# A change to a kernel

A Trainium2 kernel in raw Bass. Each change is traced through the code before it is run; then its result is given, and at the end why.

## The inputs

From the reference program:

~~~python
D_MODEL = 1024
BATCH = 1
SEQ = 512
DEPTH = 2
DEC_BATCH = 8
DEC_SEQ = 8
PAST_LEN = 2048
PAGE_SIZE = 128
N_EVEN = (DEPTH + 1) // 2
N_ODD = DEPTH // 2
ALPHA = (2 * DEPTH) ** 0.25
BETA = (8 * DEPTH) ** -0.25
LN_EPS = 1e-5
RMS_EPS = 1e-6
F32 = jnp.float32
A_WIDTH = D_MODEL // 2
POOL_WINDOWS = (2, 4, 8, 16)
A_GROUPS = len(POOL_WINDOWS)
A_GROUP_DIM = A_WIDTH // A_GROUPS
POOL_BUF = max(POOL_WINDOWS) - 1
B_WIDTH = D_MODEL // 2
B_HEADS = 4
B_HEAD_DIM = B_WIDTH // B_HEADS
CHUNK = 128
EVEN_IN = A_WIDTH + 2 * B_WIDTH
C_WIDTH = D_MODEL // 2
C_HEAD_DIM = 64
C_HEADS = C_WIDTH // C_HEAD_DIM
C_DECAY_LORA = 64
C_ICLR_LORA = 64
C_GATE_LORA = 128
C_COLS = 3 * C_WIDTH + C_DECAY_LORA + C_ICLR_LORA + C_GATE_LORA
RWKV_GN_EPS = 64e-5
D_HEADS = 8
D_NOPE = 64
D_ROPE = 32
D_VDIM = 64
Q_LORA = 256
KV_LORA = 128
D_WIDTH = D_HEADS * D_VDIM
D_COLS = Q_LORA + KV_LORA + D_ROPE
ODD_IN = C_COLS + D_COLS
MLA_SCALE = (D_NOPE + D_ROPE) ** -0.5
ROPE_BASE = 10000.0
~~~

The reference program's inputs, by name, type and shape:

~~~text
x_prompt: float32 [1, 512, 1024]
x_sample: float32 [8, 8, 1024]
state_pool_buf: float32 [1, 8, 15, 512]
state_rwkv: float32 [1, 8, 8, 64, 64]
state_shift: float32 [1, 8, 1, 1792]
cache_ckv: float32 [1, 160, 128, 128]
cache_kpe: float32 [1, 160, 128, 32]
page_table: int32 [8, 16]
ln_g: float32 [2, 2, 1024]
ln_b: float32 [2, 2, 1024]
w_in_even: float32 [1, 1024, 1536]
pool_w: float32 [1, 4, 128, 128]
pool_scale: float32 [1, 512]
sgu_ln_g: float32 [1, 512]
sgu_ln_b: float32 [1, 512]
sgu_w: float32 [1, 4, 128, 128]
sgu_b: float32 [1, 4, 128]
w_out_even: float32 [1, 1024, 1024]
w_in_odd: float32 [1, 1024, 2208]
rwkv_mu: float32 [1, 1792]
rwkv_w0: float32 [1, 512]
rwkv_w2: float32 [1, 64, 512]
rwkv_a0: float32 [1, 512]
rwkv_a2: float32 [1, 64, 512]
rwkv_g2: float32 [1, 128, 512]
rwkv_kk: float32 [1, 512]
rwkv_ka: float32 [1, 512]
rwkv_rk: float32 [1, 512]
rwkv_gn_g: float32 [1, 512]
rwkv_gn_b: float32 [1, 512]
mla_gq: float32 [1, 256]
mla_gkv: float32 [1, 128]
mla_wuq: float32 [1, 256, 768]
mla_wuk: float32 [1, 8, 128, 64]
mla_wuv: float32 [1, 8, 128, 64]
w_out_odd: float32 [1, 1024, 1024]
w_router: float32 [1024, 16]
router_bias: float32 [16]
w_gate: float32 [2, 16, 1024, 256]
w_up: float32 [2, 16, 1024, 256]
w_down: float32 [2, 16, 256, 1024]
~~~

## The kernel

This version passes the check below. Parts that the changes do not touch are left out, as marked.

~~~python
from contextlib import ExitStack
import numpy as np
import concourse.bass as bass
from concourse import mybir
ALU = mybir.AluOpType
ACT = mybir.ActivationFunctionType
AX = mybir.AxisListType
F32 = mybir.dt.float32
P = 128
D_MODEL = 1024
KC = D_MODEL // P
SEQ = 512
DEC_B, DEC_T = 8, 8
NS = DEC_B * DEC_T
T = SEQ + NS
ROWS = [P] * (SEQ // P) + [NS]
NT = len(ROWS)
# ... lines 18 to 34 left out
MLA_SCALE = (D_NOPE + D_ROPE) ** -0.5
# ... lines 36 to 38 left out
N_EXP, EPG, NG = 16, 4, 4
# ... lines 40 to 50 left out
    at = 0
# ... lines 52 to 101 left out
    half = D_ROPE // 2
# ... lines 103 to 113 left out
LAYERS = 2
# ... lines 115 to 126 left out
def prompt_pieces(t):
    before = lambda *names: [(name, t - 1, 0) for name in names] if t > 0 else []
    after = lambda *names: halves(t + 1, *names)
    return ((halves(t, "bA", "M", "kA", "N2", "M2") if t == 0 else [])
            + before("S0") + [("tokV", t, 0), ("tokA", t, 0)] + halves(t, "NX", "M4") + before("S1")
            + halves(t, "M8", "X2") + before("yS") + halves(t, "X3") + [("tokB", t, 0)] + halves(t, "G2V")
            + before("mean") + halves(t, "Y") + [("tokK", t, 0)] + before("square") + halves(t, "HT") + after("bA")
            + halves(t, "Z1") + before("var") + after("M") + halves(t, "Z2") + before("inv0", "inv1") + after("kA")
            + halves(t, "TT") + before("inv2", "inv3") + after("N2") + halves(t, "UW") + before("scale", "gate")
            + after("M2") + halves(t, "EQ", "UV"))
def sample_pieces(t):
    before = lambda *names: [(name, t - 1, 0) for name in names]
    return (before("S0") + [("tokV", t, 0), ("tokA", t, 0)] + halves(t, "X1", "M4") + before("S1")
            + [("tokB", t, 0), ("tokK", t, 0)] + before("yS") + halves(t, "X2") + before("mean") + halves(t, "G2V")
            + before("square") + halves(t, "UW") + before("var") + [("WT", t, 0)] + before("inv0", "inv1") + [("EQ", t, 0)]
            + before("inv2", "inv3") + [("pT", t, 0)] + before("scale", "gate")
            + [("pt", t, 0), ("UV", t, 0), ("mean", t, 0), ("select", t, 0), ("square", t, 0), ("up", t, 0), ("up", t, 1),
               ("var", t, 0), ("up", t, 2), ("up", t, 3)]
            + [(name, t, 0) for name in ("inv0", "inv1", "inv2", "inv3", "scale", "gate")])
# ... lines 146 to 149 left out
def attention_pieces():
# ... lines 151 to 171 left out
    return out + [("Sb", last), ("Eb", last), ("1.o", 0), ("Tb", last), ("1.p", 0), ("stats", 0), ("Ob", last), ("scale", 0),
                  ("1.o", 1), ("oT", last), ("affine", 0), ("1.p", 1), ("ydS", 0)]
# ... lines 174 to 182 left out
PREPARE_JOBS = {"c": 2, "decay": 1, "iclr": 2, "norm": 2, "dT": 1, "bonus": 2, "cum": 1}
PREPARE = ([("c", 0), ("rms", 0), ("c", 1), ("ranks", 0), ("rope", 0), ("c", 2), ("iclr", 0), ("iclr", 1), ("decay", 0),
            ("latents", 0), ("c", 3), ("iclr", 2), ("iclr", 3), ("decay", 1), ("decay", 2), ("dT", 0), ("dT", 1), ("dT", 2),
            ("c", 4), ("dT", 3), ("dT", 4), ("decay", 3), ("decay", 4), ("key", 0), ("c", 5), ("key", 1), ("c", 6),
            ("norm", 0), ("key", 2), ("c", 7), ("norm", 1), ("key", 3), ("c", 8), ("norm", 2), ("bon", 0), ("bon", 1),
            ("c", 9), ("norm", 3), ("cum", 0), ("bon", 2), ("c", 10), ("cum", 2), ("bon", 3), ("cum", 1),
# ... lines 189 to 191 left out
for layer in range(LAYERS):
# ... lines 193 to 201 left out
    else:
        for tile in range(NT):
            reserve(f"xT{tile}", 2)
# ... lines 205 to 207 left out
        for name, at in PREPARE:
            if name in PREPARE_JOBS:
                reserve(f"{name}{at}", PREPARE_JOBS[name])
        for name, tile, half in RECURRENCE:
            if name not in OFF_PE:
                reserve(f"{name}{tile}.{half}")
        for name, at in ATTENTION:
# ... lines 215 to 224 left out
LAST_E = N_EXP - 1
# ... lines 226 to 228 left out
for e in range(N_EXP + 1):
    steps = [(e + 1, "T0"), (e + 1, "T1")] + ([(LAST_E, "G0"), (LAST_E, "G1")] if e == 1 else []) + [(e - 1, "HT")]
    outputs = [(e - 1, "D0"), (e - 1, "D1")]
    for at, kind in steps + (outputs + [(e, "GU")] if e == LAST_E else [(e, "GU")] + outputs):
# ... lines 233 to 239 left out
def rec(name, tile, half=0):
# ... lines 241 to 243 left out
NYS = 3
# ... lines 245 to 255 left out
for layer in range(LAYERS):
# ... lines 257 to 276 left out
    at, out = 0, {}
# ... lines 278 to 289 left out
        at, n = spec[name]
        out[:a.shape[0], at:at + n] = np.asarray(a).reshape(a.shape[0], n)
    return out
def lay_out(i):
# ... lines 294 to 317 left out
    xs = f("x_sample").reshape(NS, D_MODEL)
    xp = f("x_prompt")[0]
    x = np.zeros((P, NT, D_MODEL), np.float32)
    x[:, 0:4] = xp.reshape(4, P, D_MODEL).transpose(1, 0, 2)
    x[0:NS, 4] = xs
    xT = np.concatenate([xp, xs]).T.reshape(KC, P, T).transpose(1, 0, 2)
    xT = np.concatenate([xT[:, :, P * t:P * t + ROWS[t]].reshape(P, -1) for t in range(NT)], 1)
# ... lines 325 to 353 left out
    return {
        "const": CONST, "stream": stream, "x": x.reshape(P, -1), "xT": xT, "even": even, "buf": buf,
# ... lines 356 to 359 left out
OUTS = {"x": (P, NT * D_MODEL), "pool_p": (P, HB * POOL_BUF), "pool_s": (P, HB * DEC_B * POOL_BUF),
        "sgu": (NS, 512), "state_p": (P, 4 * HD), "state_s": (P, 4 * DEC_B * HD), "shift": (P, CT * 9),
        "ckv": (P, NT * KV_LORA), "kpe": (P, NT * D_ROPE)}
def lay_back(o):
    x = o["x"].reshape(P, NT, D_MODEL)
# ... lines 365 to 375 left out
def program(nc, A, outs):
    ctx = ExitStack()
    with ctx:
        def sb(name, cols, rows=P):
            return ctx.enter_context(nc.sbuf_tensor(name, [rows, cols], F32))
        def sem(name):
            return ctx.enter_context(nc.semaphore(name))
        banks = [ctx.enter_context(nc.psum_tensor(f"bank{b}", [P, 512], F32)) for b in range(NBANK)]
        const = sb("const", CONST.shape[1])
        x_t = sb("x", NT * D_MODEL)
        acc_t = sb("acc", NT * D_MODEL)
        xT_t = sb("xT", KC * T)
        cat_t = sb("cat", KC * T)
        ring = sb("ring", NSLOT * SLOT)
        lnp = sb("lnp", 2 * D_MODEL)
        stat = sb("stat", 512)
        router = sb("router", (KC + 1) * N_EXP)
        WORK = 16450
        work = sb("work", WORK)
        def view(t, at, *shape):
            n = int(np.prod(shape))
            v = t[:, at:at + n]
            names = "abcd"[:len(shape)]
            if len(shape) > 1:
                v = v.rearrange(f"p ({' '.join(names)}) -> p {' '.join(names)}", **dict(zip(names, shape)))
            return v
        x = view(x_t, 0, NT, D_MODEL)
        acc = view(acc_t, 0, NT, D_MODEL)
        xT = view(xT_t, 0, KC, T)
        cat = view(cat_t, 0, KC, T)
# ... lines 406 to 411 left out
        bn6 = view(stat, 0, NT, 2, 6)
        mv = view(stat, 64, NT, 2)
        rstd = view(stat, 80, NT)
        nmr = view(stat, 88, NT)
# ... lines 416 to 430 left out
        ln_var = sem("ln_var")
        ln_std = sem("ln_std")
# ... lines 433 to 443 left out
        counted = sem("counted")
        logits_ready = sem("logits_ready")
        scores_ready = sem("scores_ready")
# ... lines 447 to 461 stand in the diff
        table_loaded = sem("table_loaded")
        mla_loaded = sem("mla_loaded")
        keys_loaded = [sem(f"keys_loaded{i}") for i in range(NPGB)]
# ... lines 465 to 494 left out
        def bank(n, *shape):
            b = banks[n % NBANK]
            if not shape:
                return b[:, :]
            m = int(np.prod(shape))
            names = "abcd"[:len(shape)]
            v = b[:, 0:m]
            if len(shape) > 1:
                v = v.rearrange(f"p ({' '.join(names)}) -> p {' '.join(names)}", **dict(zip(names, shape)))
            return v
# ... lines 505 to 511 left out
        def give(ins, n):
            ins.then_inc(emptied[n % NBANK], 1)
# ... lines 514 to 593 left out
        row = view(work, o + 2 * NT, NT, 2)
        gate2 = view(work, o + 4 * NT, NT, 2)
        total = view(work, o + 6 * NT, N_EXP)
        o += 6 * NT + N_EXP
# ... lines 598 to 605 stand in the diff
        yS = view(work, o, NYS, D_MODEL)
        o += NYS * D_MODEL
        hgS = view(work, o, D_EXP)
        hS = view(work, o + D_EXP, 2, D_EXP)
# ... lines 610 to 612 left out
        spare = [t[:, SLOT * i:SLOT * i + SLOT] for t in (cat_t, xT_t, work) for i in range(2)]
        tail_t = sb("tail", P + NS)
        gate_at = [view(cat_t, 4 * D_MODEL + P * tile, P) for tile in range(NT - 1)] + [view(tail_t, 0, P)]
        gate_by = [view(work, 4 * D_MODEL + P * tile, P) for tile in range(NT - 1)] + [view(tail_t, P, NS)]
        zero = work[:, WORK - D_MODEL - 16:WORK - 16]
# ... lines 618 to 623 stand in the diff
        o += RW_W
        stateS = view(work, o, 4, DEC_B, HD)
        o += 4 * DEC_B * HD
        assert o <= 2 * NPG * P + 512 + NH * NS, o
# ... lines 628 to 640 left out
        states = view(cat_t, 4 * T, 2 * (NT - 1) + 1, 4, HD)
        stateP = states[:, 2 * (NT - 1)]
        dec = view(stat, 128, 4, 2 * 4)
        decS = view(stat, 160, 4, DEC_B)
        ss = view(stat, 192, NT, 2)
        srs = view(stat, 202, NT, 2)
        okac = view(stat, 212, 4)
        shout = view(stat, 216, CT, 9)
        gn_eps = view(stat, 342, 1)
        kk_eps = view(stat, 343, 1)
        kappa = view(acc_t, 0, 4, T)
        beta = view(acc_t, 4 * T + 512, 4, T)
        pc = view(cat_t, 4 * T, 2, 1 + SEQ + DEC_B * (1 + DEC_T))
        PCW = 1 + SEQ + DEC_B * (1 + DEC_T)
        pd = view(acc_t, 0, NT, D_COLS)
        kp4 = view(cat_t, 4 * T + 2 * PCW, NT, 4, D_ROPE)
# ... lines 657 to 735 left out
        peak = view(stat, 350, 8)
        rsum = view(stat, 358, 4)
        rinv = view(stat, 362, 4)
        off = view(stat, 366, 1)
        max5 = view(stat, 368, 4, 5)
        sum5 = view(stat, 388, 5)
        rinvS = view(stat, 394, 1)
        peakS = view(stat, 396, 1)
        ofpair = lambda n: bank(n, 2, NH, DEC_T)
        table = ctx.enter_context(nc.sbuf_tensor("table", [1, DEC_B * NPG], mybir.dt.int32))
        by_batch = nc.dram_tensor("by_batch", [DEC_B, P, 2, KEYS_W], F32).ap()
# ... lines 747 to 753 left out
        def _(sp):
# ... lines 755 to 762 left out
            def load_xT(tile):
                sp.dma_start(xT[:, :, tok(tile)], A["xT"][:, KC * P * tile:KC * P * tile + KC * ROWS[tile]]
# ... lines 765 to 767 left out
            while n < len(BLOCKS):
# ... lines 769 to 776 left out
                if key == ("scratch", 0):
                    sp.wait_ge(table_loaded, 16)
                    for b in range(DEC_B):
                        for i in range(NPG):
                            page = sp.value_load(table[0:1, b * NPG + i:b * NPG + i + 1], min_val=0,
                                                 max_val=A["pages"].shape[0] - 1)
                            sp.dma_start(by_batch[b, :, :, P * i:P * i + P],
                                         A["pages"][bass.ds(page, 1), :, :].rearrange("o p (w n) -> (o p) w n", w=2))\
                                .then_inc(batch_gathered[b], 16)
                            g, at = i // 4, NPG * P + P * (i % 4)
                            sp.dma_start(by_batch[b, D_ROPE * g:D_ROPE * g + D_ROPE, 0, at:at + P],
                                         A["pages_kpe"][bass.ds(page, 1), :, :].rearrange("o r n -> (o r) n"))\
                                .then_inc(batch_gathered[b], 16)
                if key[0] in ("w_gu", "w_down") and n - NSLOT >= FIRST_EXPERT_BLOCK[key[1]]:
# ... lines 791 to 799 left out
                    with sp.Else():
# ... lines 801 to 811 left out
                            skipped = sum(1 for m in range(first + used, first + DENSE - 2 * NT) if m % NBANK == b)
                            sp.sem_inc(filled[b], skipped)
                            sp.sem_inc(emptied[b], skipped)
# ... lines 815 to 821 stand in the diff
                load(n, BLOCKS[n - NSLOT][1] if n >= NSLOT else None)
                n += 1
        @block.gpsimd
        def _(pool):
# ... lines 826 to 832 stand in the diff
                        pool.wait_ge(rows_ready, layer + 1)
                    r = ROWS[tile]
                    for k in range(2):
# ... lines 836 to 858 stand in the diff
                    r = ROWS[tile]
                    d = of_tile[tile % 2]
                    for half in range(2):
# ... lines 862 to 909 left out
            pool.dma_start(bufT, A["buf"].rearrange("p (g b r) -> p g b r", g=HB, b=DEC_B)).then_inc(buf_loaded, 16)
            ln_params(0)
            for m in range(4):
# ... lines 913 to 919 stand in the diff
            pool.wait_ge(vn_ready, NT)
            store(pool, outs["sgu"], vn[0:NS, NT - 1, :])
            pool.dma_start(wr, A["wr"].rearrange("p (c e) -> p c e", c=KC)).then_inc(router_loaded, 16)
# ... lines 923 to 968 left out
            for tile in range(NT):
                pool.wait_ge(ln_done, (2 * LAYERS - 1) * NT + tile + 1)
                store(pool, outs["x"][:, D_MODEL * tile:D_MODEL * tile + D_MODEL], x[:, tile, :])
# ... lines 972 to 974 left out
        def _(pe):
            def turn_x(name, norm, tile):
                r = ROWS[tile]
                pe.wait_ge(ln_done, NT * norm + tile + 1)
# ... lines 979 to 993 left out
            def mixture(layer):
                L = f"{layer}."
                def router_logits(tile):
# ... lines 997 to 1001 left out
                    for k in range(KC):
                        i = pe.matmul(bank(n)[0:ROWS[tile], 0:N_EXP], xT[:, k, tok(tile)], wr[:, k, :],
# ... lines 1004 to 1032 left out
            def own_tokens(layer):
                def turn_rows(e):
                    pe.wait_ge(xg_loaded[layer][e % NXG], 16 * (e // NXG + 1))
                    for g in range(2):
                        n = ejob(layer, e, f"T{g}")
                        claim(pe, n)
                        for k in range(4):
                            i = pe.transpose(bank(n, 4, P)[:, k, :], xg[:, e % NXG, P * (4 * g + k):P * (4 * g + k + 1)], ident)
# ... lines 1041 to 1059 left out
                def output(e):
                    sparse_weights(pe, layer, 3 * e + 2)
                    landed(pe, ejob(layer, e, "HT"), 1)
                    for half in range(2):
                        n = ejob(layer, e, f"D{half}")
                        claim(pe, n)
                        for k in range(2):
                            i = pe.matmul(bank(n), hTS[:, e % 2, k, :],
                                          sparse_slot(layer, 3 * e + 2, 2, D_MODEL)[:, k, 512 * half:512 * half + 512],
                                          start=(k == 0), stop=(k == 1))
                        done(i, n)
                def turn_gates():
                    pe.wait_ge(last_gates, layer + 1)
                    for g, tiles in enumerate((range(NT - 1), (NT - 1,))):
                        n = ejob(layer, LAST_E, f"G{g}")
# ... lines 1075 to 1080 left out
                def last_output(tile):
                    r = ROWS[tile]
                    for half in range(2):
                        n = last_job_of(layer, tile, half)
                        claim(pe, n)
                        done(pe.matmul(bank(n)[0:r, :], gate_by[tile], yS[:, LAST_E % NYS, 512 * half:512 * half + 512],
                                       start=True, stop=True), n)
                turn_rows(0)
                for e in range(N_EXP + 1):
# ... lines 1090 to 1095 left out
                    if e == LAST_E:
# ... lines 1097 to 1099 left out
                    if e > 0 and e != LAST_E:
                        output(e - 1)
                landed(pe, ejob(layer, LAST_E, "G0"), 2)
                landed(pe, ejob(layer, LAST_E, "D0"), 2)
                for tile in range(NT):
                    last_output(tile)
            def every_expert(layer):
# ... lines 1107 to 1109 left out
                for e in range(N_EXP):
                    w = [weights(pe, ("w_gu", layer, e, q)) for q in range(2)]
                    for m in range(2):
                        for s, (a, nn) in enumerate(SPLITS):
                            for u in range(2):
                                n = job(f"{L}e{e}", 4 * m + 2 * s + u)
                                claim(pe, n)
                                for k in range(KC):
                                    at = D_EXP * u + P * m
                                    i = pe.matmul(bank(n)[:, 0:nn], slot(w[k // 4], 4, 512)[:, k % 4, at:at + P],
                                                  xT[:, k, a:a + nn], start=(k == 0), stop=(k == KC - 1))
# ... lines 1121 to 1123 left out
                    for half in range(2):
                        for tile in range(NT):
                            n = job(f"{L}e{e}", 8 + NT * half + tile)
                            claim(pe, n)
                            for k in range(2):
                                i = pe.matmul(bank(n)[0:ROWS[tile], :], hT[:, e % 2, k, tok(tile)],
                                              slot(w, 2, D_MODEL)[:, k, 512 * half:512 * half + 512],
                                              start=(k == 0), stop=(k == 1))
                            done(i, n)
            def au_tile(m):
                w = weights(pe, ("ein", m // 2))
                for s, (a, nn) in enumerate(HALVES):
                    n = au_job(m, s)
                    claim(pe, n)
                    for k in range(KC):
                        i = pe.matmul(bank(n)[:, 0:nn], slot(w, KC, 256)[:, k, P * (m % 2):P * (m % 2) + P],
                                      xT[:, k, a:a + nn], start=(k == 0), stop=(k == KC - 1))
# ... lines 1141 to 1147 left out
            for tile in range(NT):
# ... lines 1149 to 1151 left out
                for q in range(2):
                    w = weights(pe, ("ein", 4 + q))
                    for k in range(4 * q, 4 * q + 4):
                        i = pe.matmul(bank(n)[0:ROWS[tile], :], xT[:, k, tok(tile)], slot(w, 4, 512)[:, k % 4, :],
# ... lines 1156 to 1178 left out
            def odd():
                def latent_rows(tile):
                    w = [weights(pe, ("oin", 7 + q)) for q in range(2)]
                    n = job(f"dtok{tile}")
                    landed(pe, job(f"xT{tile}"), 2)
                    claim(pe, n)
                    for k in range(KC):
                        i = pe.matmul(bank(n)[0:ROWS[tile], 0:D_COLS], xT[:, k, tok(tile)],
                                      slot(w[k // 4], 4, 512)[:, k % 4, 0:D_COLS], start=(k == 0), stop=(k == KC - 1))
                    done(i, n)
                for tile in range(NT):
                    turn_x(f"xT{tile}", 1, tile)
# ... lines 1191 to 1201 left out
            def prepare(name, at):
                n = job(f"{name}{at}")
                if name == "c":
                    m = C_ORDER[at]
                    w = weights(pe, ("oin", m // 2))
                    for s, (a, nn) in enumerate(HALVES):
                        claim(pe, n + s)
                        for k in range(KC):
                            i = pe.matmul(bank(n + s)[:, 0:nn], slot(w, KC, 256)[:, k, P * (m % 2):P * (m % 2) + P],
                                          xT[:, k, a:a + nn], start=(k == 0), stop=(k == KC - 1))
# ... lines 1212 to 1222 left out
                elif name == "norm":
# ... lines 1224 to 1254 left out
            def recurrence(name, tile, half):
# ... lines 1256 to 1394 left out
                elif name == "yS":
# ... lines 1396 to 1404 left out
                elif name == "mean":
                    landed(pe, rec("yS" if prompt else "UV", tile), 1)
# ... lines 1407 to 1605 left out
            if LAYERS > 1:
# ... lines 1607 to 1609 left out
        def _(act):
            step = stepper(act, act_step)
            def copy_xT(name, tile):
                for g in range(2):
                    n = job(name, g)
                    take(act, n)
                    give(act.copy(xT[:, 4 * g:4 * g + 4, tok(tile)], bank(n, 4, P)[:, :, 0:ROWS[tile]]), n)
            def norm(k, tile):
                i, r = NT * k + tile, ROWS[tile]
                act.wait_ge(ln_var, i + 1)
                act.activation(rstd[0:r, tile:tile + 1], rstd[0:r, tile:tile + 1], ACT.Sqrt).then_inc(ln_std, 1)
                act.wait_ge(ln_affine, i + 1)
                act.activation(x[0:r, tile, :], acc[0:r, tile, :], ACT.Identity, bias=nmr[0:r, tile:tile + 1],
                               scale=rstd[0:r, tile:tile + 1]).then_inc(ln_scaled, 1)
            def router_scores(layer, batch):
                a, b = BATCHES[batch]
                act.wait_ge(logits_ready, 2 * layer + batch + 1)
                act.activation(score[:, a:b, :], logit[:, a:b, :], ACT.Sigmoid).then_inc(scores_ready, 1)
            def mixture(layer):
                L = f"{layer}."
                for tile in range(NT):
                    if (layer, tile) != (1, 0):
                        norm(2 * layer, tile)
                    if tile == 3:
                        router_scores(layer, 0)
                    copy_xT(f"{L}mT{tile}", tile)
                router_scores(layer, 1)
                act.wait_ge(ln_done, (2 * layer + 1) * NT)
                for tile in range(NT):
                    r = ROWS[tile]
                    act.activation(acc[0:r, tile, :], x[0:r, tile, :], ACT.Copy, scale=ALPHA).then_inc(acc_scaled, 1)
# ... lines 1641 to 1649 left out
                with act.Else():
                    def load_rows(e):
                        act.dma_start(xg[:, e % NXG, :], xrows[P * e:P * e + P, :]).then_inc(xg_loaded[layer][e % NXG], 16)
                    def copy_output(e):
                        if e >= NYS:
# ... lines 1655 to 1662 stand in the diff
                    for e in range(-1, N_EXP + 1):
                        if e + 1 < N_EXP:
                            n = ejob(layer, e + 1, "T0")
                            take(act, n)
                            give(act.copy(xgT[:, (e + 1) % 2, 0:4, :], bank(n, 4, P)), n)
                        if e == 1:
                            n = ejob(layer, LAST_E, "G0")
                            take(act, n)
                            give(act.copy(work[:, 4 * D_MODEL:4 * D_MODEL + 4 * P], bank(n)), n)
                        if e > 0:
                            n = ejob(layer, e - 1, "HT")
                            take(act, n)
                            give(act.copy(hTS[:, (e - 1) % 2, :, :], bank(n, 2, P)), n)
                        if e == LAST_E:
# ... lines 1677 to 1686 left out
                        if e > 0 and e != LAST_E:
# ... lines 1688 to 1693 left out
            def pool_group(g):
                for s, (a, nn) in enumerate(SPLITS):
                    n = job(f"pool{g}", s)
                    take(act, n)
                    give(act.activation(cat[:, g, a:a + nn], bank(n)[:, 0:nn], ACT.Copy, scale=pscale[:, g:g + 1]), n)
# ... lines 1699 to 1703 left out
            act.activation(vrstd, vrstd, ACT.Sqrt).then_inc(vn_std, 1)
# ... lines 1705 to 1711 left out
            def latent_rows(tile):
                r = ROWS[tile]
                n = job(f"dtok{tile}")
                take(act, n)
                give(act.copy(pd[0:r, tile, :], bank(n)[0:r, 0:D_COLS]), n)
# ... lines 1717 to 1725 stand in the diff
                for name, at in PREPARE:
                    prepare(name, at)
                act.wait_ge(scaled_ready, 2 * NT)
# ... lines 1729 to 1731 left out
            def prepare(name, at):
                n = job(f"{name}{at}") if name in PREPARE_JOBS else None
                if name == "c":
                    act.wait_ge(pc_begun, max(at + 1, 2))
                    take(act, n)
                    give(act.copy(pc[:, at % 2, 1:1 + T // 2], bank(n)[:, 0:T // 2]), n)
                    take(act, n + 1)
                    act.copy(pc[:, at % 2, 1 + T // 2:1 + SEQ], bank(n + 1)[:, 0:SEQ - T // 2])
                    sample = bank(n + 1)[:, SEQ - T // 2:T // 2].rearrange("p (b t) -> p b t", b=DEC_B)
                    give(act.copy(pc[:, at % 2, 1 + SEQ:].rearrange("p (b t) -> p b t", b=DEC_B)[:, :, 1:], sample), n + 1)
                elif name == "ranks":
                    act.wait_ge(rms_sum, 1)
                    act.activation(srs, srs, ACT.Sqrt).then_inc(rms_std, 1)
# ... lines 1745 to 1755 left out
                elif name == "norm":
                    for s, (a, nn) in enumerate(SPLITS):
                        take(act, n + s)
                        give(act.activation(sq[at % 2][:, a:a + nn], bank(n + s)[:, 0:nn], ACT.Sqrt, bias=kk_eps), n + s)
                elif name == "dT":
                    r = ROWS[at]
                    take(act, n)
                    act.copy(cqT[:, :, tok(at)], bank(n, 4, P)[:, 0:2, 0:r])
                    act.copy(ckvT[:, tok(at)], bank(n, 4, P)[:, 2, 0:r])
                    give(act.copy(kpeT[:, tok(at)], bank(n, 4, P)[:, 3, 0:r]), n)
                elif name == "cum":
# ... lines 1767 to 1775 left out
                    act.activation(e[:, 0, :, 0:r], incl, ACT.Exp, scale=-DECAY)
                    act.activation(e[:, 1, :, 0:r], excl, ACT.Exp, scale=-DECAY)
                    give(act.activation(e[:, 2, :, 0:r], incl, ACT.Exp, scale=DECAY), n)
            def recurrence(name, tile, half):
# ... lines 1780 to 1783 left out
                if name == "NX":
                    take(act, n)
                    act.copy(d["N4"][0:r, half], bank(n, 4, 2, HD)[0:r, :, 0]).then_inc(n4_copied, 1)
                elif name in ("N2", "M2", "M4", "M8", "Y", "HT", "G2V"):
                    take(act, n)
                    give(act.copy(d["GV" if name == "G2V" else name][0:r, half], bank(n, 4, HD)[0:r]), n)
                elif name in ("tokA", "tokV", "tokB", "tokK"):
                    take(act, n)
                    if not prompt and name in ("tokV", "tokK"):
                        if name == "tokV":
                            act.copy(by_pair(d["V"][0:r]), bank(n, 4, 2, HD)[0:r])
                        give(act.copy(by_pair((pv if name == "tokV" else BK)[NS:P]), bank(n, 4, 2, HD)[NS:P]), n)
                    else:
                        dst = BK if name == "tokB" and not prompt else d[name[3]]
                        give(act.activation(by_pair(dst[0:r]), bank(n, 4, 2, HD)[0:r], ACT.Copy,
                                            scale=(-1.0 if name == "tokB" else 1.0)), n)
                elif name == "UW":
                    take(act, n)
                    act.copy(d["W"][0:r, half], bank(n, 4, 2, HD)[0:r, :, 0])
                    give(act.copy(d["U"][0:r, half], bank(n, 4, 2, HD)[0:r, :, 1]), n)
                elif name == "WT":
                    take(act, n)
                    give(act.copy(WQ[:, :, 0, :], bank(n, 4, NS)), n)
                elif name == "pT":
                    take(act, n)
                    for k in range(2):
                        i = act.copy(pq[:, k].rearrange("p j (b t) -> p j b t", b=DEC_B),
                                     bank(n, 4, DEC_B, 2, DEC_T)[:, :, :, k, :])
                    give(i, n)
                elif name == "UV" and prompt:
                    take(act, n)
                    act.copy(FT[:, :, half], bank(n, 4, 2, HD)[:, :, 0])
                    if tile > 0:
                        landed(act, rec("gate", tile - 1), 1)
                    give(act.copy(by_chunk(y_sb)[:, :, half], bank(n, 4, 2, HD)[:, :, 1]), n)
# ... lines 1819 to 1821 left out
                elif name == "var":
                    take(act, n)
                    give(act.activation(flat(y_sq)[:, 0:4 * r], bank(n)[:, 0:4 * r], ACT.Sqrt, bias=gn_eps), n)
# ... lines 1825 to 1827 left out
            def attention(name, at):
                n = job(f"{name}{at}") if name in ATT_JOBS else None
                pair, tile = at // 4, at % 4
                if name == "qn":
# ... lines 1832 to 1834 left out
                    for hh in range(2):
                        i = act.activation(q96[0:D_NOPE, 2 * (at % 2) + hh, :], bank(n)[HD * hh:HD * hh + HD, :], ACT.Copy,
                                           scale=-MLA_SCALE)
                    give(i, n)
                elif name == "qnS":
                    take(act, n)
                    give(act.activation(qnS, bank(n, 4, NS), ACT.Copy, scale=-MLA_SCALE), n)
                elif name == "ql":
                    take(act, n)
                    for p in range(4):
                        i = act.copy(qlatS[:, :, 2 * p + at, :], bank(n, 4, DEC_B, DEC_T)[:, p])
                    give(i, n)
                elif name == "v":
                    take(act, n)
                    give(act.copy(vals[at], bank(n)), n)
                elif name == "S":
                    keys = P * (tile + 1)
                    for hh in range(2):
# ... lines 1853 to 1856 left out
                        give(act.activation(pP[:, w, 0:keys], bank(n + hh)[:, 0:keys], ACT.Exp, scale=-1.0,
                                            bias=peak[:, w:w + 1], accum_out=rsum[:, w:w + 1]), n + hh)
                elif name == "T":
                    for hh in range(2):
# ... lines 1861 to 1863 left out
                        give(act.copy(pPT[:, 2 * (at % 2) + hh, 0:tile + 1, :], bank(n + hh, 4, P)[:, 0:tile + 1, :]), n + hh)
                elif name == "Eb":
# ... lines 1866 to 1868 left out
                    act.activation(sOwn, own_scores[:, at, :], ACT.Exp, scale=-1.0, bias=peakS, accum_out=sum5[:, 4:5])
                    n = job(f"Sb{at}")
                    for g in range(4):
                        give(act.activation(sS[:, g, :], bank(n + g), ACT.Exp, scale=-1.0, bias=peakS,
                                            accum_out=sum5[:, g:g + 1]), n + g)
                elif name == "Tb":
                    if at > 0:
                        take(act, job(f"Ob{at - 1}"))
                    for g in (0, 2, 4):
                        take(act, n + g)
                        if g < 4:
                            give(act.copy(pTs[:, 4 * g:4 * g + 4, :], bank(n + g, 4, P)), n + g)
                        else:
                            give(act.copy(pTo[0:NS], bank(n + g)[0:NS, 0:P]), n + g)
                elif name == "scale":
                    norm(2, at)
                elif name == "oT":
                    take(act, n)
                    for s in range(2):
                        i = act.copy(oTs[:, :, 2 * at + s, :], ofpair(n)[:, s])
                    give(i, n)
            if LAYERS > 1:
                odd()
                mixture(1)
            for tile in range(NT):
                norm(2 * LAYERS - 1, tile)
        @block.vector
        def _(dve):
            step = stepper(dve, dve_step)
            def row_stats(k, tile):
                r = ROWS[tile]
                for half in range(2):
                    i = dve.bn_stats(bn6[0:r, tile, half, :], acc[0:r, tile, 512 * half:512 * half + 512])
                step(i)
                step(dve.bn_aggr(mv[0:r, tile, :], bn6[0:r, tile, :, :]))
                dve.tensor_scalar(rstd[0:r, tile:tile + 1], mv[0:r, tile, 1:2], LN_EPS, None, ALU.add).then_inc(ln_var, 1)
            def scale_rows(k, tile):
                i, r = NT * k + tile, ROWS[tile]
                one = slice(tile, tile + 1)
                dve.wait_ge(ln_std, i + 1)
                step(dve.reciprocal(rstd[0:r, one], rstd[0:r, one]))
                dve.scalar_tensor_tensor(nmr[0:r, one], mv[0:r, tile, 0:1], -1.0, rstd[0:r, one], ALU.mult, ALU.mult)\
                    .then_inc(ln_affine, 1)
            def affine(k, tile):
                i, r = NT * k + tile, ROWS[tile]
                dve.wait_ge(ln_loaded, 16 * (k + 1))
                dve.wait_ge(ln_scaled, i + 1)
                step(dve.tensor_tensor(x[0:r, tile, :], x[0:r, tile, :], lnp[0:r, 0:D_MODEL], ALU.mult))
                dve.tensor_tensor(x[0:r, tile, :], x[0:r, tile, :], lnp[0:r, D_MODEL:], ALU.add).then_inc(ln_done, 1)
            def add_output(layer, half, tile):
# ... lines 1919 to 1922 left out
                give(dve.scalar_tensor_tensor(acc[0:r, tile, cols], x[0:r, tile, cols], ALPHA, bank(n)[0:r, :],
                                              ALU.mult, ALU.add), n)
            def norm_output(layer, tile):
# ... lines 1926 to 1933 left out
                row_stats(k, tile)
                scale_rows(k, tile)
                affine(k, tile)
# ... lines 1937 to 1993 left out
            def assign(layer, batch):
# ... lines 1995 to 2008 left out
                for k, one in enumerate((sel, t1)):
# ... lines 2010 to 2012 left out
                    step(dve.tensor_reduce(gate2[:, a:b, k], of(one), AX.X, ALU.add))
                i = dve.tensor_copy(rowi[:, 2 * a:2 * b], row[:, a:b].rearrange("p t k -> p (t k)"))
# ... lines 2015 to 2020 left out
            def mixture(layer):
# ... lines 2022 to 2039 left out
                dve.wait_ge(acc_scaled, NT * (layer + 1))
                flag = is_crowded(dve, layer)
                steps_before = step.count[0]
                with dve.If(flag > 0):
                    for e in range(N_EXP):
# ... lines 2045 to 2051 left out
                        for half in range(2):
                            for tile in range(NT):
# ... lines 2054 to 2057 left out
                                give(dve.scalar_tensor_tensor(acc[0:r, tile, cols], bank(n)[0:r, :], gates[0:r, tile, e:e + 1],
                                                              acc[0:r, tile, cols], ALU.mult, ALU.add), n)
                    landed_all(dve, f"{L}e{N_EXP - 1}")
                    for tile in range(NT):
                        row_stats(2 * layer + 1, tile)
                        scale_rows(2 * layer + 1, tile)
                        affine(2 * layer + 1, tile)
                steps_after = step.count[0]
                step.count[0] = steps_before
                with dve.Else():
                    def copy_output(e):
# ... lines 2069 to 2076 stand in the diff
                                              ALU.is_equal, ALU.mult)
                    i.then_inc(last_gates, 1)
                    for e in range(-1, N_EXP):
                        if e + 1 < N_EXP:
# ... lines 2081 to 2083 left out
                        if e == 1:
                            n = ejob(layer, LAST_E, "G1")
                            take(dve, n)
                            give(dve.tensor_copy(gate_by[NT - 1], bank(n)[:, 0:NS]), n)
                        if e == LAST_E:
                            copy_output(e - 1)
                        if e >= 0:
                            n = ejob(layer, e, "GU")
                            dve.wait_ge(silu_done[layer], e + 1)
# ... lines 2093 to 2128 stand in the diff
            dve.memset(vmv, 0.0)
            dve.memset(zero, 0.0)
            step(dve.memset(acc_t[:, :], 0.0))
            dve.memset(aS[:, :, :, 0:1], 0.0).then_inc(cleared, 1)
# ... lines 2133 to 2239 left out
            def prepare(name, at, begin, tail):
# ... lines 2241 to 2300 left out
                elif name == "key":
# ... lines 2302 to 2308 left out
                    if at >= 2:
                        landed(dve, job(f"norm{at - 2}"), 2)
                    mulb(sq[at % 2], alpha[:, at], alpha[:, at]).then_inc(sq_ready, 1)
                elif name == "norm":
# ... lines 2313 to 2342 left out
            def recurrence(name, tile, half):
# ... lines 2344 to 2395 left out
                elif name == "yS":
# ... lines 2397 to 2408 left out
                elif name == "scale":
# ... lines 2410 to 2555 left out
~~~

## The check

Each version is built for the chip and then run in the instruction-level simulator with its race detector on. The run must end, and the outputs must be finite and agree with the reference within bounds. A version can fail by a data race, a semaphore race, a deadlock, NaN or inf, wrong values, a read of memory that it has not written, or a refusal by the build. The simulator fills memory that was never written with NaN and refuses most reads of bytes that still belong to an earlier tile.

## Change 1, to the kernel above

~~~diff
--- before.py
+++ after.py
@@ -447,15 +447,15 @@
         early_rows = sem("early_rows")
         rows_ready = sem("rows_ready")
         rows_cleared = sem("rows_cleared")
-        last_cleared = sem("last_cleared")
         last_gates = sem("last_gates")
         acc_scaled = sem("acc_scaled")
+        gates_scattered = sem("gates_scattered")
+        gates_loaded = sem("gates_loaded")
         scattered = [sem(f"scattered{k}") for k in range(LAYERS)]
         xg_loaded = [[sem(f"xg_loaded{k}{i}") for i in range(NXG)] for k in range(LAYERS)]
         spare_loaded = [[sem(f"spare_loaded{k}{i}") for i in range(NSPARSE)] for k in range(LAYERS)]
         silu_done = [sem(f"silu_done{k}") for k in range(LAYERS)]
         y_stored = [[sem(f"y_stored{k}{i}") for i in range(NYS)] for k in range(LAYERS)]
-        combined = [sem(f"combined{k}") for k in range(LAYERS)]
         gathered = [[sem(f"gathered{k}{i}") for i in range(NT)] for k in range(LAYERS)]
         rwkv_loaded = sem("rwkv_loaded")
         state_loaded = sem("state_loaded")
@@ -598,8 +598,6 @@
         assert o <= 5600, o
         o = 5600
         xg = view(work, o, NXG, D_MODEL)
-        yg = [view(t, D_MODEL * i, D_MODEL) for t in (cat_t, work) for i in range(4)]
-        yg = [yg[2 * tile:2 * tile + 2] if tile < NT - 1 else [xg[:, 0, :], xg[:, 1, :]] for tile in range(NT)]
         o += NXG * D_MODEL
         xgT = view(work, o, 2, KC, P)
         o += 2 * D_MODEL
@@ -618,6 +616,8 @@
         rowi = ctx.enter_context(nc.sbuf_tensor("rowi", [P, NT * 2], mybir.dt.int32))
         crowded = ctx.enter_context(nc.sbuf_tensor("crowded", [1, 1], mybir.dt.int32))
         xrows = nc.dram_tensor("xrows", [(N_EXP - 1) * P + P * NT, D_MODEL], F32).ap()
+        grows = nc.dram_tensor("grows", [(N_EXP - 1) * P + P * NT, 1], F32).ap()
+        gate_of = view(stat, 400, N_EXP)
         yrows = nc.dram_tensor("yrows", [N_EXP * P, D_MODEL], F32).ap()
         o = 0
         rw_at = o
@@ -815,7 +815,7 @@
                         at = FIRST_EXPERT_BLOCK[layer]
                         for i in range(NSLOT):
                             sp.sem_inc(slot_loaded[i], 16 * sum(1 for j in range(NSLOT, 3 * N_EXP) if (at + j) % NSLOT == i))
-                        for tile in range(NT):
+                        for tile in range(3):
                             sp.wait_ge(gathered[layer][tile], 32)
                     n = rest.stop
                     continue
@@ -826,7 +826,7 @@
             def ln_params(k):
                 pool.dma_start(lnp[:, :], A["ln"][k].partition_broadcast(P)).then_inc(ln_loaded, 16)
             def pool_mixture(layer):
-                pool.wait_ge(rows_cleared, 16)
+                pool.wait_ge(rows_cleared, 48)
                 pool.wait_ge(early_rows, layer + 1)
                 for tile in range(NT):
                     if tile == BATCHES[1][0]:
@@ -836,23 +836,37 @@
                         pool.indirect_dma_start(
                             out=xrows, out_offset=bass.IndirectOffsetOnAxis(ap=rowi[0:r, 2 * tile + k:2 * tile + k + 1], axis=0),
                             in_=x[0:r, tile, :], in_offset=None).then_inc(scattered[layer], 16)
+                for tile in range(NT):
+                    r = ROWS[tile]
+                    for k in range(2):
+                        pool.indirect_dma_start(
+                            out=grows, out_offset=bass.IndirectOffsetOnAxis(ap=rowi[0:r, 2 * tile + k:2 * tile + k + 1], axis=0),
+                            in_=gate2[0:r, tile, k:k + 1], in_offset=None).then_inc(gates_scattered, 16)
                 flag = is_crowded(pool, layer)
                 with pool.If(flag > 0):
                     pool.nop()
                 with pool.Else():
+                    pool.wait_ge(gates_scattered, 32 * NT * (layer + 1))
+                    pool.dma_start(gate_of, grows[0:N_EXP * P].rearrange("(e p) o -> p (e o)", p=P), allow_slow_non_contiguous=True)\
+                        .then_inc(gates_loaded, 16)
                     for e in range(LAST_E):
                         landed(pool, ejob(layer, e, "D0"), 2)
                         pool.dma_start(yrows[P * e:P * e + P, :], yS[:, e % NYS, :]).then_inc(y_stored[layer][e % NYS], 16)
                     for i in range(NYS):
                         pool.wait_ge(y_stored[layer][i], 16 * ((LAST_E - 1 - i) // NYS + 1))
-                    pool.wait_ge(last_cleared, 16)
-                    for tile in range(NT):
+                    pool.wait_ge(acc_scaled, NT * (layer + 1))
+                    def add_rows(tile, k):
                         r = ROWS[tile]
-                        for k in range(2):
-                            pool.indirect_dma_start(
-                                out=yg[tile][k][0:r], out_offset=None, in_=yrows,
-                                in_offset=bass.IndirectOffsetOnAxis(ap=rowi[0:r, 2 * tile + k:2 * tile + k + 1], axis=0))\
-                                .then_inc(gathered[layer][tile], 16)
+                        pool.indirect_dma_start(
+                            out=acc[0:r, tile, :], out_offset=None, in_=yrows,
+                            in_offset=bass.IndirectOffsetOnAxis(ap=rowi[0:r, 2 * tile + k:2 * tile + k + 1], axis=0),
+                            compute_op=ALU.add).then_inc(gathered[layer][tile], 16)
+                    for at in range(NT + 3):
+                        if at < NT:
+                            add_rows(at, 0)
+                        if at >= 3:
+                            pool.wait_ge(gathered[layer][at - 3], 16)
+                            add_rows(at - 3, 1)
             def recurrence():
                 pool.wait_ge(scaled_ready, 2 * NT)
                 for tile in range(NT):
@@ -913,7 +927,8 @@
                 landed(pool, au_job(m, 0), 2)
             pool.dma_start(xrows[0:N_EXP * P].rearrange("(e p) d -> p e d", p=P), zero.unsqueeze(1).broadcast_to([P, N_EXP, D_MODEL]))\
                 .then_inc(rows_cleared, 16)
-            pool.dma_start(yrows[LAST_E * P:N_EXP * P, :], zero).then_inc(last_cleared, 16)
+            pool.dma_start(grows[0:N_EXP * P].rearrange("(p e) o -> p (e o)", p=P), zero[:, 0:N_EXP]).then_inc(rows_cleared, 16)
+            pool.dma_start(yrows[LAST_E * P:N_EXP * P, :], zero).then_inc(rows_cleared, 16)
             store(pool, outs["pool_p"].rearrange("p (g r) -> p g r", g=HB), aP[:, :, 16 + SEQ - POOL_BUF:])
             pool.wait_ge(buf_in_place, 1)
             store(pool, outs["pool_s"].rearrange("p (g b r) -> p g b r", g=HB, b=DEC_B), aS[:, :, :, DEC_T:])
@@ -1655,8 +1670,11 @@
                             act.wait_ge(y_stored[layer][e % NYS], 16 * (e // NYS))
                         for half in range(2 if e == LAST_E else 1):
                             n = ejob(layer, e, f"D{half}")
+                            if e == 0:
+                                act.wait_ge(gates_loaded, 16 * (layer + 1))
                             take(act, n)
-                            give(act.copy(yS[:, e % NYS, 512 * half:512 * half + 512], bank(n)), n)
+                            give(act.activation(yS[:, e % NYS, 512 * half:512 * half + 512], bank(n), ACT.Copy,
+                                                scale=1.0 if e == LAST_E else gate_of[:, e:e + 1]), n)
                     act.wait_ge(scattered[layer], 32 * NT)
                     for e in range(NXG):
                         load_rows(e)
@@ -1717,9 +1735,9 @@
             def odd():
                 norm(1, 0)
                 for tile in range(NT):
+                    copy_xT(f"xT{tile}", tile)
                     if tile + 1 < NT:
                         norm(1, tile + 1)
-                    copy_xT(f"xT{tile}", tile)
                     if tile > 0:
                         latent_rows(tile - 1)
                 latent_rows(NT - 1)
@@ -2069,8 +2087,10 @@
                         n = ejob(layer, e, "D1")
                         if e >= NYS:
                             dve.wait_ge(y_stored[layer][e % NYS], 16 * (e // NYS))
+                        if e == 0:
+                            dve.wait_ge(gates_loaded, 16 * (layer + 1))
                         take(dve, n)
-                        give(dve.tensor_copy(yS[:, e % NYS, 512:], bank(n)), n)
+                        give(dve.tensor_scalar(yS[:, e % NYS, 512:], bank(n), gate_of[:, e:e + 1], None, ALU.mult), n)
                     for tile in range(NT):
                         r = ROWS[tile]
                         i = dve.tensor_scalar(gate_at[tile][0:r], c("lastslots", r), t0[0:r, tile, LAST_E:], gates[0:r, tile, LAST_E:],
@@ -2093,36 +2113,24 @@
                             give(dve.tensor_tensor(hS[:, e % 2, :], hgS, bank(n)[:, D_EXP:], ALU.mult), n)
                         if 0 < e < LAST_E:
                             copy_output(e - 1)
-                    def add_row(tile, k):
-                        r = ROWS[tile]
-                        if k == 0:
-                            dve.wait_ge(gathered[layer][tile], 32)
-                        dve.scalar_tensor_tensor(acc[0:r, tile, :], yg[tile][k][0:r], gate2[0:r, tile, k:k + 1],
-                                                 acc[0:r, tile, :], ALU.mult, ALU.add).then_inc(combined[layer], 1)
-                        dve.wait_ge(combined[layer], 2 * tile + k + 1)
                     def add_last(tile):
                         r = ROWS[tile]
+                        dve.wait_ge(gathered[layer][tile], 32)
                         for half in range(2):
                             n = last_job_of(layer, tile, half)
                             cols = slice(512 * half, 512 * half + 512)
                             take(dve, n)
                             give(dve.tensor_tensor(acc[0:r, tile, cols], bank(n)[0:r, :], acc[0:r, tile, cols], ALU.add), n)
                         landed(dve, last_job_of(layer, tile, 0), 2)
-                        row_stats(2 * layer + 1, tile)
-                    for k in range(2):
-                        add_row(0, k)
-                    for k in range(2):
-                        add_row(1, k)
                     add_last(0)
+                    row_stats(2 * layer + 1, 0)
                     for tile in range(NT):
                         scale_rows(2 * layer + 1, tile)
-                        if tile + 2 < NT:
-                            add_row(tile + 2, 0)
-                        affine(2 * layer + 1, tile)
-                        if tile + 2 < NT:
-                            add_row(tile + 2, 1)
                         if tile + 1 < NT:
                             add_last(tile + 1)
+                        affine(2 * layer + 1, tile)
+                        if tile + 1 < NT:
+                            row_stats(2 * layer + 1, tile + 1)
                 assert step.count[0] == steps_after
             dve.memset(aP[:, :, 0:16], 0.0)
             dve.memset(stat[:, :], 0.0)
~~~

### Trace

1. Hunks, in order.
 - Semaphores: `last_cleared` and `combined` go; `gates_scattered` and `gates_loaded` come.
 - The `yg` views of cat_t, work and xg go.
 - DRAM `grows` and `gate_of` (stat columns 400 to 415) come.
 - SP waits on `gathered` for three tiles instead of five.
 - Pool: `rows_cleared` 48, ten gate scatters, one gate load, and gathers that accumulate into acc.
 - Pool prologue: three DMAs on `rows_cleared`.
 - ACT `copy_output`: gate scale and a wait.
 - ACT `odd()`: `copy_xT(tile)` moves before `norm(1, tile + 1)`.
 - DVE `copy_output`: gate multiply and a wait.
 - DVE tail: `add_row` goes; the order becomes `scale_rows(t)`, `add_last(t+1)`, `affine(t)`, `row_stats(t+1)`.

2. `rows_cleared`. The xrows, grows and yrows clears give 16 each, and the printed wait is for 48. Only all three complete DMAs give 48, so the partial-count trap of shared DMA semaphores does not arise. The clear of grows covers P*N_EXP = 2048 rows from `zero[:, 0:N_EXP]`, 16 per partition: the sizes agree. Any other wait on this semaphore would be in omitted lines.

3. Gate scatters. Is gate2 complete? `step(dve.tensor_reduce(gate2...))` precedes the rowi copy, and Pool has passed `early_rows` and `rows_ready` before the second loop. The exact increment of `rows_ready` lies in omitted lines. There are 2*5 scatters of 16 = 160 = `32 * NT * (0 + 1)`; in layer 1 the total is 320. Each wait needs every DMA, so no subset can meet it.

4. Gate load. Element P*e+p of grows goes to `gate_of[p, e]`. Row p of yS for expert e is stored at yrows row P*e+p. The indices match. Unused slots hold zero, or in layer 1 a finite stale gate, and no token gathers them. Stat columns: `peakS` ends at 397, and 416 is under 512. Omitted views cannot be checked. The initial memset of stat is far earlier in the chain. The merge `(e o)` has o of size 1, and the non-contiguous form carries its flag.

5. Scaled copies. ACT uses Copy with a [P,1] SBUF scale, as `pscale` is used. DVE has one PSUM tensor and one pointer scalar, fp32 output in SBUF: legal. Both engines wait for `gates_loaded` before e = 0, and later experts follow in program order. Can that wait hang? Pool reaches the load after the scatters and its flag read, with no dependence on expert outputs. If layer 0 were crowded and layer 1 not, 32 would never come; `last_gates` has the same Else-only increment, and the branch taken depends on data. With both layers sparse it closes.

6. Accumulating gathers. Pool waits `acc_scaled` 5 in layer 0, so every ALPHA*x row is in acc. In the loop, at = 0, 1, 2 issue k=0 for tiles 0, 1, 2; at = 3 issues tile 3 k=0, waits `gathered[0]` 16, then issues tile 0 k=1; at = 7 waits on tile 4 and issues its k=1. The Trainium skill's DMA page says an accumulate beside another access to the same bytes loses writes unless the first's semaphore is awaited. Here 16 can come only from the k=0 DMA, so the pair is ordered. DVE waits for 32 before touching acc. Accumulation is issued from GpSimd, the legal engine. Rows of the last expert add the cleared zeros.

7. SP with `range(3)`. `gathered[0]` at 32 still implies that all experts below LAST_E were stored. Ring reuse by expert 15 was not covered by the old waits on gathers either; its guard is not printed.

8. Layer boundary: who waits for whom? The last ten jobs of the layer 0 mixture are tile-major, since `landed(dve, last_job_of(layer, tile, 0), 2)` covers both halves of a tile. Number them 0 to 9: tile t has 2t and 2t+1. With eight full-bank tensors, job n reuses the bank of n-8, and `claim` needs that one given back. Jobs 8 and 9 (tile 4) need 0 and 1, freed by `add_last(0)`.

9. The next jobs are those of `odd()`. xT0 takes 10, 11 and needs 2, 3, freed by `add_last(1)`, which stands before `affine(0)`. The dtok reservations are in omitted lines 205-207. ACT's order (copy xT tile, then `latent_rows(tile - 1)`) points to xT1 = 12, 13, dtok0 = 14, xT2 = 15, 16. If each dtok came right after its own xT instead, xT2 would be 16, 17.

10. Run new ACT `odd()`. norm 0, copy xT0, norm 1. DVE: `scale_rows(1)`, `add_last(2)` frees 4, 5, `affine(1)`, `row_stats(2)`. PE transposes xT1; ACT copies it, then norm 2. DVE: `scale_rows(2)`, `add_last(3)` frees 6, 7, `affine(2)`, `row_stats(3)` raises ln_var. dtok0 (job 14) claims the bank of 6: free. ACT does `latent_rows(0)`.

11. ACT at tile = 2 runs `copy_xT("xT2")`. Job 15 needs 7: free. Job 16 needs job 8, which is tile 4 half 0, given back only by `add_last(4)`. DVE reaches `add_last(4)` only after `scale_rows(3)`, whose first line is `dve.wait_ge(ln_std, i + 1)`. That increment comes from ACT's `norm(1, 3)`, which now stands after `copy_xT("xT2")`. The cycle is: ACT waits for PE job 16, PE waits for bank 8's release by DVE, DVE waits for ACT's square root of tile 3.

12. Did the old order have it? There ACT ran `norm(1, 3)` before copying xT2, so DVE passed `scale_rows(3)`, did its affine and freed job 8. The swap creates the cycle. Were every dtok reserved after all the xT jobs, xT2 would be 14, 15, needing only tile 3, and xT3 would come after norm 3; then no cycle arises. That layout fits poorly with the interleaved ACT order.

13. DVE tail arithmetic otherwise: statistics of t+1 follow `add_last(t+1)` and its `landed`, and bn6, mv and rstd are indexed per tile, so nothing collides. yrows and grows rewrites in layer 1 follow the gathered waits and the gates_loaded waits through the norms.

14. Weighing: the gate path and the accumulating gathers close on their waits. The forecast is a hang at the start of layer 1, at the second half of xT2, on any schedule, given interleaved dtok jobs. The remaining doubt is the unprinted reservation order.

Verdict before the run: it deadlocks (chance of passing: 21 in 100).

### Result

The version deadlocked.

~~~text
DeadlockException: Deadlock detected!
simulate(): machine quiescent with 27 timeline(s) still parked — deadlock:
  core 0 I-13285: parked on SemWait { wait: SyncWait { sync_type: semaphore, id: 103, ant_name: Some("filled3"), wait_mode: sem_ge_imm, wait_value: Some(45), wait_reg: None }, receive_overhead_ns: 8 }
  core 0 I-15770: parked on SemWait { wait: SyncWait { sync_type: semaphore, id: 138, ant_name: Some("ln_std"), wait_mode: sem_ge_imm, wait_value: Some(9), wait_reg: None }, receive_overhead_ns: 7 }
[cut]
~~~

## Trying a fix

Step 11 found it. `ln_std` at 9 is `scale_rows` of tile 3, norm 1: 5 + 3 + 1. `filled3` at 45 is likely ACT's take of xT2's second half; the message is cut. Tile 3's norm must precede that copy, so the swap in `odd()` is reversed.

~~~diff
--- before.py
+++ after.py
@@ -1736,7 +1736,7 @@
                 norm(1, 0)
                 for tile in range(NT):
-                    copy_xT(f"xT{tile}", tile)
                     if tile + 1 < NT:
                         norm(1, tile + 1)
+                    copy_xT(f"xT{tile}", tile)
                     if tile > 0:
                         latent_rows(tile - 1)
~~~

ACT now supplies tile 3's square root before copying xT2. DVE can then pass `scale_rows(3)`, and `add_last(4)` frees the bank that PE claims. Each norm(1, t+1) needs only `row_stats(t+1)`, after `affine(t)`, whose scaling ACT has already issued. No count or space changes. The remaining risk is a hidden fault in layer 1: reuse of `grows` and `gate_of`, an omitted view of stat, or the shortened SP wait. Chance of passing: 86 in 100.

The patched version passed the check.

The run confirms that the deadlock is gone; it was not run on a chip. The patch cures it by taking the `odd()` hunk back, and gives up the copy of xT before the next norm. "Tile 3's norm must precede" is too strong: the root that raises `ln_std` is enough. "needs only `row_stats(t+1)`" is false: `norm` also waits for `ln_affine` from `scale_rows(t+1)`. The job behind `filled3` is a guess at left-out lines.

## Why change 1 failed

The deciding rule comes from the code: an engine stopped at a wait cannot issue the later increment that others need. Before the change, `norm(1, tile + 1)` stood ahead of `copy_xT(f"xT{tile}", tile)`, so the root of tile 3 was issued before ACT could stop at xT2. The same waits in the same program order would hang a chip too (not run).

The trace in hindsight. The verdict before the run was right. Steps 10 and 11 decided it, and they hold: at tile = 2 ACT takes xT2 before the root of tile 3. The counts hold on recount, given interleaved dtok jobs: tile 4 at 8 and 9, xT0 at 10 and 11, dtok0 at 14, xT2 at 15 and 16, eight banks back from 16 to 8.

Step 9 guessed the dtok places from ACT's order, and steps 8 and 11 rest on left-out numbering. The deadlock speaks against step 12's layout with all dtok jobs last, but cannot tell which half of xT2 stuck. On the printed lines, step 5's case of a crowded layer 0 and a sparse layer 1 stands unchanged in the patched version, whose patch leaves the gates alone.

To carry over. When a wait for a job in a reused PSUM bank is moved ahead of other work on one engine, list which earlier job holds that bank and check that its release does not need, directly or through other engines, an increment that this engine now issues only after the wait.
